# Attention logits moved to split F32R operands with the causal mask added last, value products merged, and SBUF buffers trimmed to make room

A Trainium2 kernel in Tile, reviewed for correctness before it was run.

## The reference

~~~python
import jax, jax.numpy as jnp
from jax import lax
import numpy as np
D_MODEL = 1024
BATCH = 1
SEQ = 256
DEPTH = 2
N_A = DEPTH // 2
N_B = DEPTH - N_A
M_HEADS = 4
M_DQK = 128
M_DV = D_MODEL // M_HEADS
M_CHUNK = 64
M_SPLITS = [M_HEADS * M_DQK, 2 * M_HEADS * M_DQK, 2 * M_HEADS * M_DQK + M_HEADS * M_DV,
            2 * M_HEADS * M_DQK + 2 * M_HEADS * M_DV, 2 * M_HEADS * M_DQK + 2 * M_HEADS * M_DV + M_HEADS]
M_IN = 2 * M_HEADS * M_DQK + 2 * M_HEADS * M_DV + 2 * M_HEADS
A_HEADS = 8
A_DH = D_MODEL // A_HEADS
ROT_DIM = A_DH // 4
ROPE_THETA = 500000.0
MOBA_BLOCK = 256
MOBA_TOPK = 3
Q_BLOCK = 128
D_FF = 2816
CONV_W = 3
EPS = 1e-6
kernel_name = 'yoco_mlstm_moba_convffn'
def rmsnorm(x, g):
    xf = x.astype(jnp.float32)
    y = xf * lax.rsqrt(jnp.mean(xf * xf, axis=-1, keepdims=True) + EPS)
    return (y * g.astype(jnp.float32)).astype(x.dtype)
def rope_tables(s_len):
    pos = jnp.arange(s_len, dtype=jnp.float32)
    inv = ROPE_THETA ** (-jnp.arange(0, ROT_DIM, 2, dtype=jnp.float32) / ROT_DIM)
    ang = pos[:, None] * inv[None, :]
    return jnp.cos(ang), jnp.sin(ang)
def apply_partial_rope(t, cos, sin):
    half = ROT_DIM // 2
    t1, t2, rest = t[..., :half], t[..., half:ROT_DIM], t[..., ROT_DIM:]
    c = cos[None, :, None, :].astype(t.dtype)
    s = sin[None, :, None, :].astype(t.dtype)
    return jnp.concatenate([t1 * c - t2 * s, t2 * c + t1 * s, rest], axis=-1)
def mlstm_chunkwise(q, k, v, i_pre, f_pre):
    b_, s_, h_, dk = q.shape
    nc = s_ // M_CHUNK
    def to_chunks(t):
        t = t.astype(jnp.float32).reshape((b_, nc, M_CHUNK, h_) + t.shape[3:])
        return jnp.moveaxis(jnp.moveaxis(t, 1, 0), 3, 2)
    qc, kc, vc = to_chunks(q), to_chunks(k), to_chunks(v)
    ic = to_chunks(i_pre)
    lfc = to_chunks(jax.nn.log_sigmoid(f_pre.astype(jnp.float32)))
    tri = jnp.tril(jnp.ones((M_CHUNK, M_CHUNK), dtype=bool))
    def step(carry, inp):
        c_st, n_st, m_st = carry
        qb, kb, vb, ib, lfb = inp
        bcum = jnp.cumsum(lfb, axis=-1)
        dmat = jnp.where(tri, bcum[..., :, None] - bcum[..., None, :] + ib[..., None, :], -jnp.inf)
        inter = bcum + m_st[..., None]
        m_t = jnp.maximum(inter, jnp.max(dmat, axis=-1))
        w_inter = jnp.exp(inter - m_t)
        s = jnp.einsum('bhtd,bhsd->bhts', qb, kb) * jnp.exp(dmat - m_t[..., None])
        num = w_inter[..., None] * jnp.einsum('bhtd,bhde->bhte', qb, c_st) + jnp.einsum('bhts,bhse->bhte', s, vb)
        den = w_inter * jnp.einsum('bhtd,bhd->bht', qb, n_st) + jnp.sum(s, axis=-1)
        h = num / jnp.maximum(jnp.abs(den), jnp.exp(-m_t))[..., None]
        b_last = bcum[..., -1]
        g = b_last[..., None] - bcum + ib
        m_new = jnp.maximum(b_last + m_st, jnp.max(g, axis=-1))
        decay = jnp.exp(b_last + m_st - m_new)
        wk = jnp.exp(g - m_new[..., None])[..., None] * kb
        c_new = decay[..., None, None] * c_st + jnp.einsum('bhsd,bhse->bhde', wk, vb)
        n_new = decay[..., None] * n_st + jnp.sum(wk, axis=-2)
        return (c_new, n_new, m_new), h
    dv = v.shape[-1]
    init = (jnp.zeros((b_, h_, dk, dv), jnp.float32), jnp.zeros((b_, h_, dk), jnp.float32),
            jnp.zeros((b_, h_), jnp.float32))
    _, hs = lax.scan(step, init, (qc, kc, vc, ic, lfc))
    return jnp.transpose(hs, (1, 0, 3, 2, 4)).reshape(b_, s_, h_, dv)
def mlstm_mixer(x, norm_g, w_in, b_gates, h_norm_g, w_out):
    b_, s_, _ = x.shape
    u = rmsnorm(x, norm_g) @ w_in
    q, k, v, o, gi, gf = jnp.split(u, M_SPLITS, axis=-1)
    q = q.reshape(b_, s_, M_HEADS, M_DQK) * (M_DQK ** -0.5)
    k = k.reshape(b_, s_, M_HEADS, M_DQK)
    v = v.reshape(b_, s_, M_HEADS, M_DV)
    i_pre = gi.astype(jnp.float32) + b_gates[0]
    f_pre = gf.astype(jnp.float32) + b_gates[1]
    h = mlstm_chunkwise(q, k, v, i_pre, f_pre)
    h = rmsnorm(h, h_norm_g.reshape(M_HEADS, M_DV)).reshape(b_, s_, M_HEADS * M_DV)
    h = h * jax.nn.sigmoid(o.astype(jnp.float32))
    return h.astype(x.dtype) @ w_out
def conv_ffn(x, norm_g, w_up, conv_w, conv_b, w_down):
    s_ = x.shape[1]
    u = rmsnorm(x, norm_g) @ w_up
    up = jnp.pad(u, ((0, 0), (CONV_W - 1, 0), (0, 0)))
    c = conv_b + up[:, 0:s_] * conv_w[0]
    for j in range(1, CONV_W):
        c = c + up[:, j:j + s_] * conv_w[j]
    val, gate = jnp.split(c, 2, axis=-1)
    return (jax.nn.silu(gate) * val) @ w_down
def shared_kv(x, norm_g, w_kv, k_norm_g, cos, sin):
    b_, s_, _ = x.shape
    kv = rmsnorm(x, norm_g) @ w_kv
    k, v = jnp.split(kv, 2, axis=-1)
    k = apply_partial_rope(rmsnorm(k.reshape(b_, s_, A_HEADS, A_DH), k_norm_g), cos, sin)
    v = v.reshape(b_, s_, A_HEADS, A_DH)
    nb = -(-s_ // MOBA_BLOCK)
    pad = nb * MOBA_BLOCK - s_
    k = jnp.pad(k, ((0, 0), (0, pad), (0, 0), (0, 0)))
    v = jnp.pad(v, ((0, 0), (0, pad), (0, 0), (0, 0)))
    kb = k.reshape(b_, nb, MOBA_BLOCK, A_HEADS, A_DH).transpose(0, 3, 1, 2, 4)
    vb = v.reshape(b_, nb, MOBA_BLOCK, A_HEADS, A_DH).transpose(0, 3, 1, 2, 4)
    kmean = jnp.mean(kb.astype(jnp.float32), axis=3).astype(kb.dtype)
    return kb, vb, kmean
def moba_mixer(x, norm_g, w_q, q_norm_g, w_o, kb, vb, kmean, cos, sin):
    b_, s_, _ = x.shape
    q = (rmsnorm(x, norm_g) @ w_q).reshape(b_, s_, A_HEADS, A_DH)
    q = apply_partial_rope(rmsnorm(q, q_norm_g), cos, sin) * (A_DH ** -0.5)
    q = q.transpose(0, 2, 1, 3)
    nb = kb.shape[2]
    n_topk = min(MOBA_TOPK, nb)
    bidx = jnp.arange(b_)[:, None, None, None]
    hidx = jnp.arange(A_HEADS)[None, :, None, None]
    n_sel = n_topk * MOBA_BLOCK
    def attend_block(qi):
        start = qi * Q_BLOCK
        cur = start // MOBA_BLOCK
        qb = lax.dynamic_slice_in_dim(q, start, Q_BLOCK, axis=2)
        gate = jnp.einsum('bhqd,bhnd->bhqn', qb, kmean).astype(jnp.float32)
        gate = jnp.where(jnp.arange(nb) < cur, gate, -jnp.inf)
        _, sel = lax.top_k(gate, n_topk)
        sel_valid = jnp.arange(n_topk) < cur
        kg = kb[bidx, hidx, sel]
        vg = vb[bidx, hidx, sel]
        l_sel = jnp.einsum('bhqd,bhqjkd->bhqjk', qb, kg).astype(jnp.float32)
        l_sel = jnp.where(sel_valid[:, None], l_sel, -jnp.inf).reshape(b_, A_HEADS, Q_BLOCK, n_sel)
        ko = lax.dynamic_index_in_dim(kb, cur, axis=2, keepdims=False)
        vo = lax.dynamic_index_in_dim(vb, cur, axis=2, keepdims=False)
        l_own = jnp.einsum('bhqd,bhkd->bhqk', qb, ko).astype(jnp.float32)
        qpos = start + jnp.arange(Q_BLOCK)
        kpos = cur * MOBA_BLOCK + jnp.arange(MOBA_BLOCK)
        l_own = jnp.where(kpos[None, :] <= qpos[:, None], l_own, -jnp.inf)
        p = jax.nn.softmax(jnp.concatenate([l_sel, l_own], axis=-1), axis=-1).astype(vb.dtype)
        p_sel = p[..., :n_sel].reshape(b_, A_HEADS, Q_BLOCK, n_topk, MOBA_BLOCK)
        p_own = p[..., n_sel:]
        return jnp.einsum('bhqjk,bhqjkd->bhqd', p_sel, vg) + jnp.einsum('bhqk,bhkd->bhqd', p_own, vo)
    o = lax.map(attend_block, jnp.arange(s_ // Q_BLOCK))
    o = o.transpose(1, 0, 3, 2, 4).reshape(b_, s_, A_HEADS * A_DH)
    return o @ w_o
def setup_inputs(seed: int = 0) -> dict:
    key = jax.random.key(seed)
    ks = jax.random.split(key, 20)
    f32 = jnp.float32
    def w(k, shape, fan_in, scale=1.0):
        return jax.random.normal(k, shape, f32) * (scale * fan_in ** -0.5)
    def gain(k, shape):
        return 1.0 + 0.05 * jax.random.normal(k, shape, f32)
    res_scale = (2 * DEPTH) ** -0.5
    gate_base = jnp.stack([jnp.zeros((M_HEADS,), f32), jnp.linspace(3.0, 6.0, M_HEADS, dtype=f32)])
    return {
        'x': jax.random.normal(ks[0], (BATCH, SEQ, D_MODEL), f32),
        'a_norm': gain(ks[1], (N_A, D_MODEL)),
        'a_w_in': w(ks[2], (N_A, D_MODEL, M_IN), D_MODEL),
        'a_b_gates': gate_base[None] + 0.1 * jax.random.normal(ks[3], (N_A, 2, M_HEADS), f32),
        'a_h_norm': gain(ks[4], (N_A, M_HEADS * M_DV)),
        'a_w_out': w(ks[5], (N_A, D_MODEL, D_MODEL), D_MODEL, res_scale),
        'kv_norm': gain(ks[6], (D_MODEL,)),
        'w_kv': w(ks[7], (D_MODEL, 2 * D_MODEL), D_MODEL),
        'k_norm': gain(ks[8], (A_DH,)),
        'b_norm': gain(ks[9], (N_B, D_MODEL)),
        'b_w_q': w(ks[10], (N_B, D_MODEL, D_MODEL), D_MODEL),
        'b_q_norm': gain(ks[11], (N_B, A_DH)),
        'b_w_o': w(ks[12], (N_B, D_MODEL, D_MODEL), D_MODEL, res_scale),
        'f_norm': gain(ks[13], (DEPTH, D_MODEL)),
        'f_w_up': w(ks[14], (DEPTH, D_MODEL, 2 * D_FF), D_MODEL),
        'f_conv_w': w(ks[15], (DEPTH, CONV_W, 2 * D_FF), CONV_W),
        'f_conv_b': 0.02 * jax.random.normal(ks[16], (DEPTH, 2 * D_FF), f32),
        'f_w_down': w(ks[17], (DEPTH, D_FF, D_MODEL), D_FF, res_scale),
    }
def reference(x, a_norm, a_w_in, a_b_gates, a_h_norm, a_w_out, kv_norm, w_kv, k_norm,
              b_norm, b_w_q, b_q_norm, b_w_o, f_norm, f_w_up, f_conv_w, f_conv_b, f_w_down):
    cos, sin = rope_tables(x.shape[1])
    h = x
    kb = vb = kmean = None
    for l in range(DEPTH):
        if l < N_A:
            h = h + mlstm_mixer(h, a_norm[l], a_w_in[l], a_b_gates[l], a_h_norm[l], a_w_out[l])
        else:
            j = l - N_A
            h = h + moba_mixer(h, b_norm[j], b_w_q[j], b_q_norm[j], b_w_o[j], kb, vb, kmean, cos, sin)
        h = h + conv_ffn(h, f_norm[l], f_w_up[l], f_conv_w[l], f_conv_b[l], f_w_down[l])
        if l == N_A - 1:
            kb, vb, kmean = shared_kv(h, kv_norm, w_kv, k_norm, cos, sin)
    return h
_drawn_inputs = setup_inputs
def setup_inputs(seed=0):
    import zlib
    import numpy as np
    out = dict(_drawn_inputs(seed))
    spreads = {}
    factors = {'a_h_norm': 4.074,
     'kv_norm': 8.0,
     'k_norm': 8.0,
     'b_norm': 8.0,
     'b_q_norm': 8.0,
     'f_conv_b': 5.018}
    for name, (base, spread) in spreads.items():
        noise = np.random.default_rng([zlib.crc32(name.encode()), seed]).standard_normal(out[name].shape)
        drawn = base * np.exp(spread * noise) if base else spread * noise
        out[name] = __import__('jax').numpy.asarray(drawn.astype(out[name].dtype))
    for name, factor in factors.items():
        out[name] = (out[name] * factor).astype(out[name].dtype)
    return out
~~~

## The kernel before

This version passed the check below.

~~~python
import math
from contextlib import ExitStack
import numpy as np
import concourse.bass as bass
import concourse.tile as tile
from concourse import mybir
from concourse._compat import with_exitstack
from concourse.masks import make_identity
F32 = mybir.dt.float32
F32R = mybir.dt.float32r
BF16 = mybir.dt.bfloat16
AF = mybir.ActivationFunctionType
OP = mybir.AluOpType
AX = mybir.AxisListType
P = 128
D = 1024
S = 256
KD = D // P
NT = S // P
FF = 2816
KF = FF // P
MH = 4
MQ = 128
MV = 256
AH = 8
DH = 128
ROT = 32
HALF = 16
EPS = 1e-6
BIG = 1e30
L = 2
DEFER = 3
AHEAD = 2
GROUP = 4
HOLD = 4
WARM = 8
WHOLE = 6
PIECES = 2
C_KVNORM, C_BNORM, C_FNORM, C_HN = 0, 8, 16, 32
C_KG, C_QG = 40, 41
C_CW = 42
C_CB = C_CW + L * 3 * 2 * KF
N_PAR = C_CB + L * 2 * KF
C_WG, C_ANORM = 0, KD * 2 * MH
N_FIRST = C_ANORM + KD
R_G, R_KG, R_QG = 0, 2 * MH, 2 * MH + ROT
N_ROW = 2 * MH + 2 * ROT
class Once:
    def __init__(self, make):
        self.make, self.made = make, None
    def __call__(self):
        if self.made is None:
            self.made = self.make()
        return self.made
def mix(steps, items=()):
    items, now = list(items), 0.0
    for cost, step in steps:
        while items and items[0][0] <= now:
            items.pop(0)[1]()
        step()
        now += cost
    for _, item in items:
        item()
@with_exitstack
def yoco_kernel(ctx: ExitStack, tc: tile.TileContext, A, out):
    nc = tc.nc
    ctx.enter_context(tc.manual_schedule(engines={mybir.EngineType.PE}))
    const = ctx.enter_context(tc.tile_pool(name="const", bufs=1))
    keep = ctx.enter_context(tc.tile_pool(name="keep", bufs=1))
    wraw = ctx.enter_context(tc.tile_pool(name="wraw", bufs=3))
    wsp = ctx.enter_context(tc.tile_pool(name="wsp", bufs=4))
    work = ctx.enter_context(tc.tile_pool(name="work", bufs=2))
    pacc = ctx.enter_context(tc.tile_pool(name="pacc", bufs=5, space=bass.MemoryType.PSUM))
    pmis = ctx.enter_context(tc.tile_pool(name="pmis", bufs=3, space=bass.MemoryType.PSUM))
    hT = keep.tile([P, KD, S], F32, name="hT")
    fst = const.tile([P, N_FIRST], F32, name="fst")
    par = const.tile([P, N_PAR], F32, name="par")
    row = const.tile([P, N_ROW], F32, name="row")
    rope = const.tile([P, NT, 2, ROT], F32, name="rope")
    raw0 = wraw.tile([P, 2048], F32, name="raw")
    nc.sync.dma_start(hT[:, 0], A["xT"][:, 0])
    nc.sync.dma_start(fst, A["first"])
    nc.sync.dma_start(hT[:, 1], A["xT"][:, 1])
    for j in range(4):
        c = slice(j * 512, (j + 1) * 512)
        nc.sync.dma_start(raw0[:, c], A["w_kq"][0, :, c])
        if j < 3:
            k = slice(2 * j + 2, 2 * j + 4)
            nc.sync.dma_start(hT[:, k], A["xT"][:, k])
    raw1 = wraw.tile([P, 2048], F32, name="raw")
    for j in range(2):
        c = slice(j * 1024, (j + 1) * 1024)
        nc.sync.dma_start(raw1[:, c], A["w_kq"][1, :, c])
        if j == 0:
            nc.sync.dma_start(row, A["row"].to_broadcast([P, N_ROW]))
    wgs = wsp.tile([P, 2048], F32R, name="hi")[:, :KD * P]
    mhalf = const.tile([P, 8], F32, name="mhalf")
    nc.gpsimd.memset(mhalf, -0.5)
    nc.scalar.activation(const.tile([P, 1], F32, name="tables"), mhalf[:, :1], AF.Exp)
    warm = const.tile([P, 512], BF16, name="warm")
    nc.vector.memset(warm, 0.0)
    for j in range(WARM):
        ps = pmis.tile([P, 512], F32, name="mis")
        nc.tensor.matmul(ps, warm[:, :P], warm, start=True, stop=True)
    nc.gpsimd.memset(wgs.bitcast(F32), 0.0)
    ident = const.tile([P, P], F32, name="ident")
    make_identity(nc, ident)
    both8 = const.tile([P, 2 * MH], F32, name="both8")
    nc.gpsimd.tensor_tensor(out=both8, in0=ident[:, :2 * MH], in1=ident[:, 2 * MH:4 * MH], op=OP.add)
    sel = const.tile([P, MH, P], F32, name="sel")
    nc.gpsimd.memset(sel, 0.0)
    nc.gpsimd.affine_select(out=sel, in_=sel, pattern=[[-1, MH], [0, P]],
                            compare_op=OP.not_equal, fill=1.0, base=0, channel_multiplier=1)
    tri = const.tile([P, S], F32, name="tri")
    nc.gpsimd.memset(tri, 1.0)
    nc.gpsimd.affine_select(out=tri[:, :P], in_=tri[:, :P], pattern=[[1, P]],
                            compare_op=OP.is_ge, fill=0.0, base=0, channel_multiplier=-1)
    cmask = const.tile([P, S], F32, name="cmask")
    nc.gpsimd.memset(cmask, 0.0)
    nc.gpsimd.affine_select(out=cmask[:, :P], in_=cmask[:, :P], pattern=[[1, P]],
                            compare_op=OP.is_ge, fill=BIG, base=0, channel_multiplier=-1)
    identb = const.tile([P, P], BF16, name="identb")
    nc.gpsimd.tensor_copy(identb, ident)
    amaskf = const.tile([P, S], F32, name="amaskf")
    nc.gpsimd.memset(amaskf, 0.0)
    nc.gpsimd.affine_select(out=amaskf[:, P:], in_=amaskf[:, P:], pattern=[[-1, P]],
                            compare_op=OP.is_ge, fill=-BIG, base=0, channel_multiplier=1)
    amask = const.tile([P, S], BF16, name="amask")
    nc.gpsimd.tensor_copy(amask, amaskf)
    def unit(src, length, raw=None, pieces=PIECES):
        if raw is None:
            raw = wraw.tile([P, 2048], F32, name="raw")[:, :length]
            nc.sync.dma_start(raw, src)
        hi = wsp.tile([P, 2048], F32R, name="hi")[:, :length]
        lo = wsp.tile([P, 2048], F32R, name="lo")[:, :length]
        for j in range(pieces):
            c = slice(j * length // pieces, (j + 1) * length // pieces)
            nc.scalar.activation(hi[:, c], raw[:, c], AF.Copy)
            nc.vector.tensor_tensor(lo[:, c], raw[:, c], hi[:, c].bitcast(F32), OP.subtract)
        return hi, lo
    def split(hi, lo, src, g=None):
        if g is None:
            nc.scalar.activation(hi, src, AF.Copy)
            nc.vector.tensor_tensor(lo, src, hi.bitcast(F32), OP.subtract)
        else:
            nc.scalar.activation(hi, src, AF.Copy, scale=g)
            nc.vector.scalar_tensor_tensor(lo, src, g, hi.bitcast(F32), op0=OP.mult, op1=OP.subtract)
    def operand(pool, name, n):
        ts = [pool.tile([P, 2 * S], F32R, name=f"{name}{k}") for k in range(n)]
        return [t[:, :S] for t in ts], [t[:, S:] for t in ts], ts
    setA = operand(keep, "xa", KD)
    setB = operand(keep, "xb", KD)
    sqacc = keep.tile([P, S], F32, name="sqacc")
    def squares(k, eng):
        if k == 0:
            nc.scalar.activation(sqacc, hT[:, k], AF.Square)
        else:
            sq = work.tile([P, S], F32, name="sq")
            nc.scalar.activation(sq, hT[:, k], AF.Square)
            eng.tensor_tensor(out=sqacc, in0=sqacc, in1=sq, op=OP.add)
    def feed(k, gains):
        for col, (xh, xl, _) in gains:
            split(xh[k], xl[k], hT[:, k], par[:, col + k:col + k + 1])
        squares(k, nc.vector if k == KD - 1 else nc.gpsimd)
    class Rstd:
        def sums(self):
            ps = pmis.tile([P, 512], F32, name="mis")
            for t in range(NT):
                nc.tensor.matmul(ps[:, t:t + 1], sqacc[:, t * P:(t + 1) * P], tri[:, P:P + 1], start=True, stop=True)
            ms = work.tile([P, NT], F32, name="ms")
            nc.vector.tensor_scalar(ms, ps[:, :NT], 1.0 / D, EPS, op0=OP.mult, op1=OP.add)
            self.rc = work.tile([P, NT], F32, name="rc")
            nc.gpsimd.tensor_tensor(out=self.rc, in0=ms, in1=mhalf[:, :NT], op=OP.pow)
        def row(self):
            pb = pmis.tile([P, 512], F32, name="mis")
            for t in range(NT):
                nc.tensor.transpose(pb[:, t * P:(t + 1) * P], self.rc[:, t:t + 1].to_broadcast([P, P]), ident)
            self.rB = work.tile([P, S], F32, name="rB")
            nc.scalar.activation(self.rB, pb[:, :S], AF.Copy)
    def steps_w(ps, w, at, x, ks, kall, done=None, apart=True, alone=(True, True)):
        xh, xl, both = x
        def one(k):
            (hi, lo), p = w(), ps()
            c = slice(at(k), at(k) + P)
            last = k == kall - 1
            def high():
                if not apart:
                    for n, xs in enumerate((xh, xl)):
                        nc.tensor.matmul(p[:, :S], hi[:, c], xs[k], start=alone[0] and k == 0 and n == 0,
                                         stop=alone[1] and last and n == 1)
                    return
                nc.tensor.matmul(p, hi[:, c], both[k], start=k == 0, stop=last)
            if k == 0:
                high()
            nc.tensor.matmul(p[:, :S], lo[:, c], xh[k], start=False, stop=False)
            if k > 0:
                high()
            if last and done is not None:
                done(p)
        return [(0.32, lambda k=k: one(k)) for k in ks]
    def steps_x(t, units, x, done):
        xh, xl, _ = x
        ts = slice(t * P, (t + 1) * P)
        ps = Once(acc)
        def one(k):
            (hi, lo), p = units[k // 4](), ps()
            c = slice((k % 4) * 512, (k % 4 + 1) * 512)
            nc.tensor.matmul(p, xh[k][:, ts], hi[:, c], start=k == 0, stop=False)
            nc.tensor.matmul(p, xh[k][:, ts], lo[:, c], start=False, stop=False)
            nc.tensor.matmul(p, xl[k][:, ts], hi[:, c], start=False, stop=k == KD - 1)
            if k == KD - 1:
                done(t, p)
        return [(0.64, lambda k=k: one(k)) for k in range(KD)]
    def block_x(src, first, x, done):
        u = [Once(lambda j=j: unit(src[first + j], 2048)) for j in range(2)]
        return [s for t in range(NT) for s in steps_x(t, u, x, done)]
    def acc():
        return pacc.tile([P, 512], F32, name="acc")
    def whole(ps):
        y = work.tile([P, S], F32, name="whole", bufs=WHOLE)
        nc.scalar.activation(y, ps[:, S:], AF.Copy)
        nc.vector.tensor_tensor(y, ps[:, :S], y, OP.add)
        return y
    def mis():
        return pmis.tile([P, 512], F32, name="mis")
    def residual(n, ps, gains, apart=True):
        nc.vector.tensor_tensor(hT[:, n], ps[:, :S], hT[:, n], OP.add)
        if apart:
            nc.vector.tensor_tensor(hT[:, n], ps[:, S:], hT[:, n], OP.add)
        if gains is None:
            nc.sync.dma_start(out[:, n, :], hT[:, n])
        else:
            feed(n, gains)
    def project_out(src, x, gains, items):
        w = [Once(lambda u=u: unit(src[u], 2048)) for u in range(4)]
        ps = [Once(acc) for n in range(KD)]
        def st(n, ks):
            return steps_w(ps[n], w[n // 2], lambda k: k * 256 + (n % 2) * P, x, ks, KD,
                           lambda p: residual(n, p, gains, False), False)
        mix([s for n in range(GROUP) for s in st(n, range(KD // 2))], items)
        mix([s for n in range(GROUP) for s in st(n, range(KD // 2, KD))])
        for n in range(GROUP, KD):
            mix(st(n, range(KD)))
    def conv_ffn(l, gains):
        r = Rstd()
        with tc.tile_pool(name=f"ffn{l}", bufs=1, reuse_waits="tile") as fp, \
                tc.tile_pool(name=f"ffw{l}", bufs=2, reuse_waits="tile") as fw:
            act = operand(fp, "f", KF)
            ah, al, _ = act
            def conv(u, c):
                w = [par[:, C_CW + (l * 3 + j) * 2 * KF + c:][:, :1] for j in range(3)]
                b = par[:, C_CB + l * 2 * KF + c:][:, :1]
                y = fw.tile([P, S], F32, name="y", bufs=4)
                nc.scalar.activation(y, u, AF.Identity, bias=b, scale=w[2])
                for j in (1, 0):
                    d = 2 - j
                    nc.vector.scalar_tensor_tensor(y[:, d:], u[:, :S - d], w[j], y[:, d:],
                                                   op0=OP.mult, op1=OP.add)
                return y
            def finish(i, ps):
                if i < DEFER:
                    u = [work.tile([P, S], F32, name="whole", bufs=WHOLE) for half in range(2)]
                    for half in range(2):
                        nc.vector.tensor_tensor(u[half], ps()[:, half * S:(half + 1) * S], r.rB, OP.mult)
                else:
                    u = [whole(ps[half]()) for half in range(2)]
                y = [conv(u[half], half * KF + i) for half in range(2)]
                sg = fw.tile([P, S], F32, name="sg", bufs=2)
                nc.scalar.activation(sg, y[1], AF.Silu)
                a = fw.tile([P, S], F32, name="a", bufs=2)
                nc.gpsimd.tensor_tensor(out=a, in0=sg, in1=y[0], op=OP.mult)
                nc.scalar.activation(ah[i], a, AF.Copy)
                nc.gpsimd.tensor_tensor(out=al[i], in0=a, in1=ah[i].bitcast(F32), op=OP.subtract)
            def rescale():
                r.row()
                g0 = C_FNORM + l * KD
                for k in range(KD):
                    xs = fw.tile([P, S], F32, name="xs", bufs=4)
                    nc.vector.scalar_tensor_tensor(xs, hT[:, k], par[:, g0 + k:g0 + k + 1], r.rB,
                                                   op0=OP.mult, op1=OP.mult)
                    nc.scalar.activation(setB[0][k], xs, AF.Copy)
                    nc.gpsimd.tensor_tensor(out=setB[1][k], in0=xs, in1=setB[0][k].bitcast(F32), op=OP.subtract)
            def pair(i, ks):
                def place(half):
                    return ps[i][half] if i >= DEFER else lambda: ps[i]()[:, half * S:(half + 1) * S]
                return [s for half in range(2)
                        for s in steps_w(place(half), w[i], lambda k, half=half: k * 256 + half * P,
                                         setB if i >= DEFER else setA, ks, KD, apart=i >= DEFER,
                                         alone=(i >= DEFER or half == 0, i >= DEFER or half == 1))]
            w = [Once(lambda i=i: unit(A["w_up"][l, i], 2048)) for i in range(KF)]
            ps = [Once(acc) if i < DEFER else [Once(acc) for half in range(2)] for i in range(KF)]
            mix([s for k in range(KD) for i in range(AHEAD) for s in pair_k(pair, i, k)],
                [(4.4, r.sums), (6.0, rescale)])
            for i in range(AHEAD):
                finish(i, ps[i])
            for i in range(AHEAD, KF):
                mix(pair(i, range(KD)))
                finish(i, ps[i])
            wd = [Once(lambda i=i: unit(A["w_down"][l, i], 11 * P)) for i in range(2 * KD)]
            pd = [Once(acc) for n in range(KD)]
            def down(n, ks):
                apart = gains is not None or n < KD - 1
                return [s for k in ks for s in
                        steps_w(pd[n], wd[2 * n + k // 11], lambda q: (q % 11) * P, act, [k], KF,
                                lambda p: residual(n, p, gains, apart), apart)]
            for ks in (range(KF // 2), range(KF // 2, KF)):
                for n in range(HOLD):
                    mix(down(n, ks))
            for n in range(HOLD, KD):
                mix(down(n, range(KF)))
    def pair_k(pair, i, k):
        return pair(i, [k])
    wgv = wgs.rearrange("p (k m) -> p k m", k=KD)
    split(wgv[:, :, :2 * MH], wgv[:, :, 2 * MH:4 * MH],
          fst[:, :KD * 2 * MH].rearrange("p (k m) -> p k m", k=KD))
    for k in range(KD):
        split(setA[0][k], setA[1][k], hT[:, k], fst[:, C_ANORM + k:C_ANORM + k + 1])
    for k in range(KD):
        sq = work.tile([P, S], F32, name="sq") if k > 0 else sqacc
        nc.gpsimd.tensor_tensor(out=sq, in0=hT[:, k], in1=hT[:, k], op=OP.mult)
        if k > 0:
            nc.vector.tensor_tensor(sqacc, sqacc, sq, OP.add)
    with tc.tile_pool(name="mls", bufs=1, reuse_waits="tile") as mp, \
            tc.tile_pool(name="mlw", bufs=2, reuse_waits="tile") as mw:
        r = Rstd()
        psg = acc()
        grow = []
        lf = mp.tile([P, NT, MH], F32, name="lf")
        gs = mp.tile([P, NT, 2 * MH], F32, name="gs")
        fc = mp.tile([P, NT, MH], F32, name="fc")
        av = mp.tile([P, NT, MH], F32, name="av")
        em = mp.tile([P, NT, MH], F32, name="em")
        mxs = [mp.tile([P, P + S], F32, name="mx0"), mp.tile([MH, P + S], F32, name="mx1")]
        mx = [t[:MH] for t in mxs]
        nc.gpsimd.memset(mxs[0], 0.0)
        nc.gpsimd.memset(mx[1][:, :P], 0.0)
        mrow = mxs[0][:, P:]
        mh = mp.tile([P, S], F32R, name="mh")
        ml = mp.tile([P, S], F32R, name="ml")
        selr = mp.tile([P, MH, P], F32R, name="selr")
        for z in (mh, ml):
            nc.gpsimd.memset(z.bitcast(F32), 0.0)
        nc.scalar.activation(selr, sel, AF.Copy)
        E = [mp.tile([P, 384], F32, name=f"E{h}") for h in range(MH)]
        def gates():
            pt = mis()
            for t in range(NT):
                nc.tensor.matmul(pt[:, t * 2 * MH:(t + 1) * 2 * MH], grow[0][:, t * P:(t + 1) * P], both8,
                                 start=True, stop=True)
            for t in range(NT):
                nc.vector.scalar_tensor_tensor(gs[:, t], pt[:, t * 2 * MH:(t + 1) * 2 * MH], r.rc[:, t:t + 1],
                                               row[:, R_G:R_G + 2 * MH], op0=OP.mult, op1=OP.add)
            fg = gs[:, :, MH:]
            nc.vector.scalar_tensor_tensor(lf, fg, -1.0, fg, op0=OP.mult, op1=OP.min)
            nc.scalar.activation(lf, lf, AF.Exp)
            nc.scalar.activation(lf, lf, AF.Ln, bias=1.0)
            nc.vector.scalar_tensor_tensor(lf, fg, 0.0, lf, op0=OP.min, op1=OP.subtract)
        def sums_f():
            pf = mis()
            nc.tensor.matmul(pf[:, :MH], tri[:, :P], lf[:, 0], start=True, stop=True)
            nc.tensor.matmul(pf[:, MH:2 * MH], tri[:, P:], lf[:, 0], start=True, stop=False)
            nc.tensor.matmul(pf[:, MH:2 * MH], tri[:, :P], lf[:, 1], start=False, stop=True)
            nc.scalar.activation(fc.rearrange("p t h -> p (t h)"), pf[:, :NT * MH], AF.Copy)
            nc.gpsimd.tensor_tensor(out=av, in0=gs[:, :, :MH], in1=fc, op=OP.subtract)
        def maxima():
            pa = mis()
            for t in range(NT):
                nc.tensor.transpose(pa[:MH, t * P:(t + 1) * P], av[:, t], ident)
            nc.vector.tensor_scalar(mx[0][:, P:], pa[:MH, :S], 0.0, None, op0=OP.max)
            src = 0
            for step in range(8):
                d = 1 << step
                nc.vector.tensor_tensor(mx[1 - src][:, P:], mx[src][:, P:],
                                        mx[src][:, P - d:P + S - d], OP.max)
                src = 1 - src
            split(mh[:MH], ml[:MH], mrow[:MH])
        def floors():
            pc = mis()
            for t in range(NT):
                nc.tensor.transpose(pc[:, t * P:(t + 1) * P], mrow[:, t * P:(t + 1) * P], ident)
            nc.vector.tensor_tensor(em, pc[:, :S].rearrange("p (t h) -> p t h", t=NT)[:, :, :MH], fc, OP.add)
            nc.scalar.activation(em, em, AF.Exp, scale=-1.0)
        def decay(h):
            mb = mis()[:, :S]
            nc.tensor.matmul(mb, selr[:, h], mh, start=True, stop=False)
            nc.tensor.matmul(mb, selr[:, h], ml, start=False, stop=True)
            e = E[h]
            nc.vector.scalar_tensor_tensor(e[:, :S], mb, av[:, 0, h:h + 1], cmask,
                                           op0=OP.subtract, op1=OP.max)
            nc.vector.scalar_tensor_tensor(e[:, S:], mb[:, P:], av[:, 1, h:h + 1], cmask[:, :P],
                                           op0=OP.subtract, op1=OP.max)
            nc.scalar.activation(e, e, AF.Exp, scale=-1.0)
        kq = [mp.tile([P, S], F32, name=f"kq{j}") for j in range(2 * MH)]
        wk = [Once(lambda u=u: unit(A["w_kq"][u], 2048, *((raw0, 4), (raw1, 2), (), ())[u])) for u in range(4)]
        pk = [Once(acc) for j in range(2 * MH)]
        def kq_done(j):
            nc.vector.tensor_tensor(kq[j], whole(pk[j]()), r.rB, OP.mult)
        def kq_steps(j):
            return steps_w(pk[j], wk[j // 2], lambda k: k * 256 + (j % 2) * P, setA, range(KD), KD,
                           (lambda p: kq_done(j)) if j > 2 else None)
        def row_done():
            r.row()
            for j in range(3):
                kq_done(j)
        def gate_step(k):
            nc.tensor.matmul(psg, wgs[:, k * P:(k + 1) * P], setA[2][k], start=k == 0, stop=k == KD - 1)
            if k == KD - 1:
                grow.append(whole(psg))
        sg = [(0.22, lambda k=k: gate_step(k)) for k in range(KD)]
        s0, s1 = kq_steps(0), kq_steps(1)
        mix([s for k in range(KD) for s in (sg[k], s0[k], s1[k])])
        mix(kq_steps(2)[:1])
        nc.sync.dma_start(par, A["par"])
        mix(kq_steps(2)[1:] + [s for j in range(3, 8) for s in kq_steps(j)],
            [(1.5, r.sums), (3.2, gates), (3.2, row_done), (9.6, sums_f), (14.0, maxima)])
        PT = [[mp.tile([P, 384], F32R, name=f"PT{h}{j}") for j in range(2)] for h in range(MH)]
        def scores(h):
            ps = mis()
            kT, qT = kq[h], kq[MH + h]
            nc.tensor.matmul(ps[:, :S], kT[:, :P], qT, start=True, stop=True)
            nc.tensor.matmul(ps[:, S:384], kT[:, P:], qT[:, P:], start=True, stop=True)
            nc.vector.scalar_tensor_tensor(E[h], ps[:, :384], MQ ** -0.5, E[h], op0=OP.mult, op1=OP.mult)
            hi, lo = PT[h]
            nc.scalar.activation(hi, E[h], AF.Copy)
            nc.gpsimd.tensor_tensor(out=lo, in0=E[h], in1=hi.bitcast(F32), op=OP.subtract)
        V = [[mp.tile([P, MH, MV + 2], F32R, name=f"V{t}{j}") for j in range(2)] for t in range(NT)]
        for t in range(NT):
            for j in range(2):
                nc.gpsimd.memset(V[t][j][:, :, MV:].bitcast(F32), 0.0)
            nc.gpsimd.memset(V[t][0][:, :, MV:MV + 1].bitcast(F32), 1.0)
        def v_done(nb):
            def done(t, ps):
                hi, lo = (v[:, 2 * nb:2 * nb + 2, :MV] for v in V[t])
                p = ps.rearrange("p (h d) -> p h d", h=2)
                nc.scalar.activation(hi, p, AF.Copy, scale=r.rc[:, t:t + 1])
                nc.vector.scalar_tensor_tensor(lo, p, r.rc[:, t:t + 1], hi.bitcast(F32),
                                               op0=OP.mult, op1=OP.subtract)
            return done
        hs = {}
        ssh = mp.tile([P, MH, NT], F32, name="ssh")
        rh = mp.tile([P, MH, NT], F32, name="rh")
        def head(h, t):
            pn = mis()[:, :MV + 2]
            cs = [slice(0, P)] if t == 0 else [slice(P, S), slice(S, 384)]
            for j, c in enumerate(cs):
                for n, (x, v) in enumerate(((0, 0), (0, 1), (1, 0))):
                    nc.tensor.matmul(pn, PT[h][x][:, c], V[j][v][:, h], start=j == 0 and n == 0,
                                     stop=j == t and n == 2)
            pn = pn[:, :MV + 1]
            dn = mw.tile([P, 1], F32, name="dn")
            nc.vector.tensor_scalar(dn, pn[:, MV:], -1.0, em[:, t, h:h + 1],
                                    op0=OP.mult, op1=OP.max)
            nc.vector.tensor_tensor(dn, pn[:, MV:], dn, OP.max)
            nc.vector.reciprocal(dn, dn)
            y = kq[t * MH + h]
            nc.scalar.activation(y, pn[:, :MV], AF.Copy, scale=dn)
            junk = mw.tile([P, MV], F32, name="junk")
            nc.scalar.activation(junk, y, AF.Square, accum_out=ssh[:, h, t:t + 1])
            hs[h, t] = y
            if t == NT - 1:
                nc.vector.tensor_scalar(rh[:, h], ssh[:, h], 1.0 / MV, EPS, op0=OP.mult, op1=OP.add)
                nc.gpsimd.tensor_tensor(out=rh[:, h], in0=rh[:, h], in1=mhalf[:, :NT], op=OP.pow)
        def o_done(nb):
            def done(t, ps):
                og = mw.tile([P, 512], F32, name="og")
                nc.scalar.activation(og, ps, AF.Sigmoid, scale=r.rc[:, t:t + 1])
                for h in (2 * nb, 2 * nb + 1):
                    y = hs[h, t]
                    nc.vector.scalar_tensor_tensor(y, y, rh[:, h, t:t + 1], og[:, (h % 2) * MV:(h % 2 + 1) * MV],
                                                   op0=OP.mult, op1=OP.mult)
            return done
        def turn(h):
            pt = pmis.tile([P, 2, S], F32, name="mis")
            for t in range(NT):
                for j in range(2):
                    nc.tensor.transpose(pt[:, j, t * P:(t + 1) * P], hs[h, t][:, j * P:(j + 1) * P], ident)
            for j in range(2):
                n = 2 * h + j
                split(setB[0][n], setB[1][n], pt[:, j], par[:, C_HN + n:C_HN + n + 1])
        def at(t0, dt, fn, args):
            return [(t0 + dt * i, lambda a=a: fn(*a)) for i, a in enumerate(args)]
        mix(block_x(A["w_vo"], 0, setA, v_done(0)))
        nc.sync.dma_start(rope, A["rope"])
        mix(block_x(A["w_vo"], 2, setA, v_done(1)),
            at(1.8, 0.6, decay, [(h,) for h in range(MH)]) + [(4.2, floors)]
            + at(5.1, 1.2, scores, [(h,) for h in range(MH)]))
        mix(block_x(A["w_vo"], 4, setA, o_done(0)), at(0.9, 1.05, head, [(h, t) for h in range(MH) for t in range(NT)]))
        mix(block_x(A["w_vo"], 6, setA, o_done(1)), at(2.6, 1.3, turn, [(0,), (1,)]))
        project_out(A["w_out"], setB, [(C_FNORM, setA)], at(2.8, 1.3, turn, [(2,), (3,)]))
    tab = const.tile([P, 2, NT, 2, ROT], F32, name="tab")
    gcol = const.tile([P, 2], F32, name="gcol")
    nc.gpsimd.tensor_copy(gcol, par[:, C_KG:C_KG + 2])
    nc.gpsimd.memset(gcol[:ROT], 1.0)
    for i in range(2):
        g = row[:, R_KG + i * ROT:R_KG + (i + 1) * ROT]
        nc.gpsimd.tensor_tensor(out=tab[:, i, :, 0], in0=rope[:, :, 0], op=OP.mult,
                                in1=g[:, None].to_broadcast([P, NT, ROT]))
        for a in range(2):
            ha, hb = slice(a * HALF, (a + 1) * HALF), slice((1 - a) * HALF, (2 - a) * HALF)
            nc.gpsimd.tensor_tensor(out=tab[:, i, :, 1, ha], in0=rope[:, :, 1, ha], op=OP.mult,
                                    in1=g[:, None, hb].to_broadcast([P, NT, HALF]))
    conv_ffn(0, [(C_KVNORM, setA), (C_BNORM, setB)])
    with tc.tile_pool(name="att", bufs=1, reuse_waits="tile") as mp, \
            tc.tile_pool(name="atw", bufs=2, reuse_waits="tile") as mw:
        r = Rstd()
        kqT = [mp.tile([P, AH, S], F32, name=nm) for nm in ("kT", "qT")]
        kT, qT = kqT
        ys = {}
        cq = mp.tile([P, NT, 2, 4], F32, name="cq")
        ncq = mp.tile([P, NT, 2, 4], F32, name="ncq")
        def heads(i, nb):
            def done(t, ps):
                y = mw.tile([P, 4, DH], F32, name=f"y{t}")
                yf = y.rearrange("p h d -> p (h d)")
                nc.scalar.activation(yf, ps, AF.Copy, scale=r.rc[:, t:t + 1])
                sq = mw.tile([P, 4, DH], F32, name="sq4")
                nc.scalar.activation(sq.rearrange("p h d -> p (h d)"), yf, AF.Square)
                def factor():
                    ss = mw.tile([P, 4], F32, name="ss")
                    nc.vector.tensor_reduce(ss, sq, AX.X, OP.add)
                    nc.vector.tensor_scalar(ss, ss, 1.0 / DH, EPS, op0=OP.mult, op1=OP.add)
                    c = mw.tile([P, 4], F32, name="c")
                    nc.gpsimd.tensor_tensor(out=c, in0=ss, in1=mhalf[:, :4], op=OP.pow)
                    return c
                if i == 0:
                    c = factor()
                    nc.vector.tensor_tensor(y, y, c[:, :, None].to_broadcast([P, 4, DH]), OP.mult)
                r1 = mw.tile([P, 4, 2, HALF], F32, name="r1")
                r2 = mw.tile([P, 4, 2, HALF], F32, name="r2")
                y2 = y[:, :, :ROT].rearrange("p h (a b) -> p h a b", a=2)
                cs = tab[:, i, t, 0, :].rearrange("p (a b) -> p a b", a=2)[:, None].to_broadcast([P, 4, 2, HALF])
                nc.vector.tensor_tensor(r1, y2, cs, OP.mult)
                for a in range(2):
                    sn = tab[:, i, t, 1, a * HALF:(a + 1) * HALF][:, None].to_broadcast([P, 4, HALF])
                    nc.vector.tensor_tensor(r2[:, :, a], y2[:, :, 1 - a], sn, OP.mult)
                nc.vector.tensor_tensor(y2, r1, r2, OP.add)
                if i == 1:
                    c = factor()
                    nc.vector.tensor_scalar(cq[:, t, nb], c, DH ** -0.5, None, op0=OP.mult)
                    nc.vector.tensor_scalar(ncq[:, t, nb], c, -(DH ** -0.5), None, op0=OP.mult)
                ys[i, nb, t] = y
            return done
        def turn(i, nb, t):
            pt = pmis.tile([P, 4, P], F32, name="mis")
            for h in range(4):
                nc.tensor.transpose(pt[:, h], ys[i, nb, t][:, h], ident)
            nc.scalar.activation(kqT[i][:, 4 * nb:4 * nb + 4, t * P:(t + 1) * P], pt, AF.Copy,
                                 scale=gcol[:, i:i + 1])
        prs = [mp.tile([P, 384], F32, name=f"pr{h}") for h in range(AH)]
        TS = ((0, slice(0, P)), (1, slice(P, 384)))
        def logits(h):
            ps = acc()
            nc.tensor.matmul(ps[:, :P], identb, amask[:, P:], start=True, stop=False)
            nc.tensor.matmul(ps[:, :P], qT[:, h, :P], kT[:, h, :P], start=False, stop=True)
            nc.tensor.matmul(ps[:, P:384], identb, amask, start=True, stop=False)
            nc.tensor.matmul(ps[:, P:384], qT[:, h, P:], kT[:, h], start=False, stop=True)
            pr = prs[h]
            st = mw.tile([P, 4, NT], F32, name="st")
            for t, c in TS:
                nc.vector.tensor_reduce(st[:, 0, t:t + 1], ps[:, c], AX.X, OP.max)
            nc.vector.tensor_tensor(st[:, 1], st[:, 0], ncq[:, :, h // 4, h % 4], OP.mult)
            for t, c in TS:
                nc.scalar.activation(pr[:, c], ps[:, c], AF.Exp, bias=st[:, 1, t:t + 1],
                                     scale=cq[:, t, h // 4, h % 4:h % 4 + 1], accum_out=st[:, 2, t:t + 1])
            nc.vector.reciprocal(st[:, 3], st[:, 2])
            for t, c in TS:
                nc.vector.tensor_scalar(pr[:, c], pr[:, c], st[:, 3, t:t + 1], None, op0=OP.mult)
        def turn_p(h):
            pt = mis()
            for j in range(3):
                nc.tensor.transpose(pt[:, j * P:(j + 1) * P], prs[h][:, j * P:(j + 1) * P], ident)
            nc.scalar.activation(prs[h], pt[:, :384], AF.Copy)
        V = [mp.tile([P, D], F32, name=f"V{t}") for t in range(NT)]
        def v_done(nb):
            return lambda t, ps: nc.scalar.activation(
                V[t][:, nb * 512:(nb + 1) * 512], ps, AF.Copy, scale=r.rc[:, t:t + 1])
        def values(h):
            po, pT = mis(), prs[h]
            hc = slice(h * DH, (h + 1) * DH)
            nc.tensor.matmul(po[:, :P], V[0][:, hc], pT[:, :P], start=True, stop=True)
            nc.tensor.matmul(po[:, P:S], V[0][:, hc], pT[:, P:S], start=True, stop=False)
            nc.tensor.matmul(po[:, P:S], V[1][:, hc], pT[:, S:], start=False, stop=True)
            split(setB[0][h], setB[1][h], po[:, :S])
        def it(t, fn, *a):
            return (t, lambda: fn(*a))
        W = A["w_kqv"]
        mix(block_x(W, 0, setA, heads(0, 0)), [it(4.4, r.sums)])
        mix(block_x(W, 2, setA, heads(0, 1)), [it(3.5, turn, 0, 0, 0), it(8.5, turn, 0, 0, 1)])
        mix(block_x(W, 4, setB, heads(1, 0)), [it(3.5, turn, 0, 1, 0), it(8.5, turn, 0, 1, 1), it(9.2, turn, 1, 0, 0)])
        mix(block_x(W, 6, setB, heads(1, 1)),
            [it(4.5, turn, 1, 0, 1)] + [it(6.0 + 1.2 * h, logits, h) for h in range(4)])
        mix(block_x(W, 8, setA, v_done(0)),
            [it(0.5, turn, 1, 1, 0), it(1.0, turn_p, 0), it(2.2, turn_p, 1), it(3.6, turn_p, 2),
             it(4.8, turn_p, 3), it(5.2, turn, 1, 1, 1)] + [it(6.2 + 1.2 * h, logits, 4 + h) for h in range(4)])
        mix(block_x(W, 10, setA, v_done(1)),
            [it(1.0 + h, values, h) for h in range(4)] + [it(5.0 + h, turn_p, 4 + h) for h in range(4)])
        project_out(A["w_o"], setB, [(C_FNORM + KD, setA)], [it(1.0 + 0.6 * h, values, 4 + h) for h in range(4)])
    conv_ffn(1, None)
def _cols(w):
    k, n = w.shape
    return w.reshape(k // P, P, n // 256, 256).transpose(2, 1, 0, 3).reshape(n // 256, P, -1)
def _rows(w):
    k, n = w.shape
    return w.reshape(2, 4, P, n // 512, 512).transpose(3, 0, 2, 1, 4).reshape(n // 256, P, 2048)
def _layout(i):
    f = np.float32
    q, k, v, o = 512, 512, 1024, 1024
    w = i["a_w_in"][0]
    wq, wk, wv, wo = w[:, :512], w[:, 512:1024], w[:, 1024:2048], w[:, 2048:3072]
    wg = w[:, 3072:3080]
    col = lambda a: a.reshape(-1, P).T
    par = [col(i["kv_norm"]), col(i["b_norm"][0]), col(i["f_norm"]), col(i["a_h_norm"][0]),
           col(i["k_norm"]), col(i["b_q_norm"][0]), col(i["f_conv_w"]), col(i["f_conv_b"])]
    pos = np.arange(S, dtype=f)
    inv = np.float32(500000.0) ** (-np.arange(0, ROT, 2, dtype=f) / np.float32(ROT))
    ang = pos[:, None] * inv[None, :]
    c, s = np.cos(ang), np.sin(ang)
    rope = np.stack([np.concatenate([c, c], 1), np.concatenate([-s, s], 1)], 1)
    up = []
    for l in range(L):
        u = i["f_w_up"][l].reshape(KD, P, 2, KF, P)
        up.append(u.transpose(3, 1, 0, 2, 4).reshape(KF, P, 2048))
    dn = []
    for l in range(L):
        d = i["f_w_down"][l].reshape(2, 11, P, KD, P)
        dn.append(d.transpose(3, 0, 2, 1, 4).reshape(2 * KD, P, 11 * P))
    wkv = i["w_kv"]
    arrays = {
        "xT": i["x"][0].T.reshape(KD, P, S).transpose(1, 0, 2),
        "first": np.concatenate([wg.reshape(KD, P, 8).transpose(1, 0, 2).reshape(P, -1),
                                 col(i["a_norm"][0])], 1),
        "par": np.concatenate(par, 1),
        "row": np.concatenate([i["a_b_gates"][0].reshape(-1), i["k_norm"][:ROT], i["b_q_norm"][0, :ROT]])[None],
        "rope": rope.astype(f).reshape(NT, P, 2, ROT).transpose(1, 0, 2, 3),
        "w_kq": np.concatenate([_cols(wk), _cols(wq)]),
        "w_vo": np.concatenate([_rows(wv), _rows(wo)]),
        "w_out": _cols(i["a_w_out"][0]),
        "w_kqv": np.concatenate([_rows(wkv[:, :D]), _rows(i["b_w_q"][0]), _rows(wkv[:, D:])]),
        "w_o": _cols(i["b_w_o"][0]),
        "w_up": np.stack(up),
        "w_down": np.stack(dn),
    }
    return {n: np.ascontiguousarray(a) for n, a in arrays.items()}
def kernel(**inputs):
    import concourse.bacc as _bacc
    from concourse.bass_utils import run_bass_kernel_spmd as _run
    arrays = _layout({n: np.asarray(a) for n, a in inputs.items()})
    nc = _bacc.Bacc("TRN2", target_bir_lowering=False, num_devices=1)
    aps = {n: nc.dram_tensor(n, a.shape, mybir.dt.from_np(a.dtype), kind="ExternalInput").ap()
           for n, a in arrays.items()}
    out = nc.dram_tensor("outT", (P, KD, S), F32, kind="ExternalOutput").ap()
    with tile.TileContext(nc, schedule_with_timeline_sim=True) as tc:
        yoco_kernel(tc, aps, out)
    r = _run(nc, [arrays], core_ids=[0])
    o = r.results[0]["outT"]
    return o.transpose(2, 1, 0).reshape(1, S, D)
~~~

## The change

The attention keys and queries are kept as high and low F32R parts, so each logits block becomes three F32R matmuls instead of one full fp32 matmul. The causal mask shrinks to one 128×128 diagonal tile that is accumulated at the end of each block, and the two V[0] products in `values` become one 256-column matmul. The doubled key and query storage is paid for by fewer `whole`, `rB` and `sq4` buffers, a smaller mask, and by moving `sel` and `cmask` into the scoped mLSTM pool.

~~~diff
--- before.py
+++ after.py
@@ -33,9 +33,9 @@
 AHEAD = 2
 GROUP = 4
 HOLD = 4
 WARM = 8
-WHOLE = 6
+WHOLE = 4
 PIECES = 2
 C_KVNORM, C_BNORM, C_FNORM, C_HN = 0, 8, 16, 32
 C_KG, C_QG = 40, 41
 C_CW = 42
@@ -106,27 +106,19 @@
     ident = const.tile([P, P], F32, name="ident")
     make_identity(nc, ident)
     both8 = const.tile([P, 2 * MH], F32, name="both8")
     nc.gpsimd.tensor_tensor(out=both8, in0=ident[:, :2 * MH], in1=ident[:, 2 * MH:4 * MH], op=OP.add)
-    sel = const.tile([P, MH, P], F32, name="sel")
-    nc.gpsimd.memset(sel, 0.0)
-    nc.gpsimd.affine_select(out=sel, in_=sel, pattern=[[-1, MH], [0, P]],
-                            compare_op=OP.not_equal, fill=1.0, base=0, channel_multiplier=1)
     tri = const.tile([P, S], F32, name="tri")
     nc.gpsimd.memset(tri, 1.0)
     nc.gpsimd.affine_select(out=tri[:, :P], in_=tri[:, :P], pattern=[[1, P]],
                             compare_op=OP.is_ge, fill=0.0, base=0, channel_multiplier=-1)
-    cmask = const.tile([P, S], F32, name="cmask")
-    nc.gpsimd.memset(cmask, 0.0)
-    nc.gpsimd.affine_select(out=cmask[:, :P], in_=cmask[:, :P], pattern=[[1, P]],
-                            compare_op=OP.is_ge, fill=BIG, base=0, channel_multiplier=-1)
     identb = const.tile([P, P], BF16, name="identb")
     nc.gpsimd.tensor_copy(identb, ident)
-    amaskf = const.tile([P, S], F32, name="amaskf")
+    amaskf = const.tile([P, P], F32, name="amaskf")
     nc.gpsimd.memset(amaskf, 0.0)
-    nc.gpsimd.affine_select(out=amaskf[:, P:], in_=amaskf[:, P:], pattern=[[-1, P]],
+    nc.gpsimd.affine_select(out=amaskf, in_=amaskf, pattern=[[-1, P]],
                             compare_op=OP.is_ge, fill=-BIG, base=0, channel_multiplier=1)
-    amask = const.tile([P, S], BF16, name="amask")
+    amask = const.tile([P, P], BF16, name="amask")
     nc.gpsimd.tensor_copy(amask, amaskf)
     def unit(src, length, raw=None, pieces=PIECES):
         if raw is None:
             raw = wraw.tile([P, 2048], F32, name="raw")[:, :length]
@@ -174,9 +166,9 @@
         def row(self):
             pb = pmis.tile([P, 512], F32, name="mis")
             for t in range(NT):
                 nc.tensor.transpose(pb[:, t * P:(t + 1) * P], self.rc[:, t:t + 1].to_broadcast([P, P]), ident)
-            self.rB = work.tile([P, S], F32, name="rB")
+            self.rB = work.tile([P, S], F32, name="rB", bufs=1)
             nc.scalar.activation(self.rB, pb[:, :S], AF.Copy)
     def steps_w(ps, w, at, x, ks, kall, done=None, apart=True, alone=(True, True)):
         xh, xl, both = x
         def one(k):
@@ -322,8 +314,16 @@
             nc.vector.tensor_tensor(sqacc, sqacc, sq, OP.add)
     with tc.tile_pool(name="mls", bufs=1, reuse_waits="tile") as mp, \
             tc.tile_pool(name="mlw", bufs=2, reuse_waits="tile") as mw:
         r = Rstd()
+        sel = mp.tile([P, MH, P], F32, name="sel")
+        nc.gpsimd.memset(sel, 0.0)
+        nc.gpsimd.affine_select(out=sel, in_=sel, pattern=[[-1, MH], [0, P]],
+                                compare_op=OP.not_equal, fill=1.0, base=0, channel_multiplier=1)
+        cmask = mp.tile([P, S], F32, name="cmask")
+        nc.gpsimd.memset(cmask, 0.0)
+        nc.gpsimd.affine_select(out=cmask[:, :P], in_=cmask[:, :P], pattern=[[1, P]],
+                                compare_op=OP.is_ge, fill=BIG, base=0, channel_multiplier=-1)
         psg = acc()
         grow = []
         lf = mp.tile([P, NT, MH], F32, name="lf")
         gs = mp.tile([P, NT, 2 * MH], F32, name="gs")
@@ -502,19 +502,19 @@
     conv_ffn(0, [(C_KVNORM, setA), (C_BNORM, setB)])
     with tc.tile_pool(name="att", bufs=1, reuse_waits="tile") as mp, \
             tc.tile_pool(name="atw", bufs=2, reuse_waits="tile") as mw:
         r = Rstd()
-        kqT = [mp.tile([P, AH, S], F32, name=nm) for nm in ("kT", "qT")]
-        kT, qT = kqT
+        kqT = [[mp.tile([P, AH, S], F32R, name=f"{nm}T{part}") for part in ("h", "l")] for nm in ("k", "q")]
+        (kh, kl), (qh, ql) = kqT
         ys = {}
         cq = mp.tile([P, NT, 2, 4], F32, name="cq")
         ncq = mp.tile([P, NT, 2, 4], F32, name="ncq")
         def heads(i, nb):
             def done(t, ps):
                 y = mw.tile([P, 4, DH], F32, name=f"y{t}")
                 yf = y.rearrange("p h d -> p (h d)")
                 nc.scalar.activation(yf, ps, AF.Copy, scale=r.rc[:, t:t + 1])
-                sq = mw.tile([P, 4, DH], F32, name="sq4")
+                sq = mw.tile([P, 4, DH], F32, name="sq4", bufs=1)
                 nc.scalar.activation(sq.rearrange("p h d -> p (h d)"), yf, AF.Square)
                 def factor():
                     ss = mw.tile([P, 4], F32, name="ss")
                     nc.vector.tensor_reduce(ss, sq, AX.X, OP.add)
@@ -543,18 +543,20 @@
         def turn(i, nb, t):
             pt = pmis.tile([P, 4, P], F32, name="mis")
             for h in range(4):
                 nc.tensor.transpose(pt[:, h], ys[i, nb, t][:, h], ident)
-            nc.scalar.activation(kqT[i][:, 4 * nb:4 * nb + 4, t * P:(t + 1) * P], pt, AF.Copy,
-                                 scale=gcol[:, i:i + 1])
+            hi, lo = (x[:, 4 * nb:4 * nb + 4, t * P:(t + 1) * P] for x in kqT[i])
+            split(hi, lo, pt, gcol[:, i:i + 1])
         prs = [mp.tile([P, 384], F32, name=f"pr{h}") for h in range(AH)]
         TS = ((0, slice(0, P)), (1, slice(P, 384)))
         def logits(h):
             ps = acc()
-            nc.tensor.matmul(ps[:, :P], identb, amask[:, P:], start=True, stop=False)
-            nc.tensor.matmul(ps[:, :P], qT[:, h, :P], kT[:, h, :P], start=False, stop=True)
-            nc.tensor.matmul(ps[:, P:384], identb, amask, start=True, stop=False)
-            nc.tensor.matmul(ps[:, P:384], qT[:, h, P:], kT[:, h], start=False, stop=True)
+            for t, c in TS:
+                q = slice(t * P, (t + 1) * P)
+                keys = slice(0, (t + 1) * P)
+                for n, (x, y) in enumerate(((qh, kh), (qh, kl), (ql, kh))):
+                    nc.tensor.matmul(ps[:, c], x[:, h, q], y[:, h, keys], start=n == 0, stop=False)
+                nc.tensor.matmul(ps[:, c.stop - P:c.stop], identb, amask, start=False, stop=True)
             pr = prs[h]
             st = mw.tile([P, 4, NT], F32, name="st")
             for t, c in TS:
                 nc.vector.tensor_reduce(st[:, 0, t:t + 1], ps[:, c], AX.X, OP.max)
@@ -576,10 +578,9 @@
                 V[t][:, nb * 512:(nb + 1) * 512], ps, AF.Copy, scale=r.rc[:, t:t + 1])
         def values(h):
             po, pT = mis(), prs[h]
             hc = slice(h * DH, (h + 1) * DH)
-            nc.tensor.matmul(po[:, :P], V[0][:, hc], pT[:, :P], start=True, stop=True)
-            nc.tensor.matmul(po[:, P:S], V[0][:, hc], pT[:, P:S], start=True, stop=False)
+            nc.tensor.matmul(po[:, :S], V[0][:, hc], pT[:, :S], start=True, stop=False)
             nc.tensor.matmul(po[:, P:S], V[1][:, hc], pT[:, S:], start=False, stop=True)
             split(setB[0][h], setB[1][h], po[:, :S])
         def it(t, fn, *a):
             return (t, lambda: fn(*a))
~~~

## The check

The check is the build for the chip, then a run in the instruction-level simulator with its race detector on. The run must end, and the outputs must be finite and agree with the reference within bounds. The ways it can end:

A. it passes
B. a data race: two accesses to the same memory (SBUF, PSUM or DRAM) that nothing orders, a PSUM bank conflict among them
C. a semaphore race: a wait that different increments can meet, or an increment or clear that is not ordered with a wait and can change what the wait sees
D. deadlock or hang: instructions wait on each other for ever, whether the build finds the cycle, the simulator stops, or the run times out
E. NaN or inf turns up in an output or on the way
F. wrong values: finite, but they differ from the reference by more than the check allows
G. a read of memory that was never written or still holds another tile's data, or an access out of bounds
H. the build refuses the kernel: no space, an operand or instruction that the hardware rules do not allow, or a check of the builder such as low-precision accumulation
I. the chip stops the program with an error

## The review, before the run

**SBUF space (least trusted).** Per-partition bytes after the change, with small tiles padded to 32 B:
- const is about 7424, and keep is 41984 (`hT` 8192, `xa` and `xb` 32768, `sqacc` 1024).
- wraw is 24576, wsp is 65536, and work is 7296 (`sq` 2048, `ms` and `rc` 128, `rB` 1024, `whole` 4096).
- The base is therefore 146816.
- att is 53376: four key/query parts 32768, `prs` 12288, `V` 8192, `cq` and `ncq` 128.
- atw is 12480, with `sq4` at 2048.
- The peak is 212672. The Trainium skill (SBUF page) gives about 208 KiB usable, which is 212992.

It fits with at most 320 B to spare. The old peak, in the FFN, was about 211072, so capacity is known only down to that figure. A few hidden constants of 32 B each would still fit. mls grows by 3072 to 59840 and the FFN pools need 57344; both are under the 66176 left.

**Slots.**
- `WHOLE = 4`: `grow` stays live until `gates` at 3.2. `row_done` follows at the same time and takes three more slots. `kq_done(3)` comes at about 4.8 and reuses `grow`'s slot, whose reading matmuls are already earlier in PE order. The FFN holds two at a time.
- `rB` with `bufs=1`: one `row()` per mLSTM or FFN phase. The attention phase uses only `rc`, and the last readers (`kq_done(7)`, `finish(2)`) come long before the next write.
- `sq4` with `bufs=1`: written and reduced inside one `done`. The next Square waits on a DVE reduce that needs no later PE work.
- `turn` holds a `mis` bank until both ACT and DVE have read it. Neither waits on later PE work, so three banks suffice.

**PSUM in `logits`.** The t=0 group writes columns 0:128 and closes. The t=1 `start` then clears the written-bits of the whole bank but not the data, as the skill's PSUM page says. No t=0 matmul follows, so nothing is lost. The t=1 start covers 128:384 and the mask adds to 256:384, whose bits are set. Its `stop` covers only part of the group, but the unchanged deferred FFN pair already sets `stop` on one half of a bank and reads both. The DVE reductions come after all matmuls in program order, and Tile serializes accesses to the bank.

**Mask.** `amaskf` is fully memset. `affine_select` keeps p−j≥0, so `amask[q, key]` is −1e30 above the diagonal. `ps[:, c.stop - P:c.stop]` is 0:128 for t=0 and 256:384 for t=1, exactly the diagonal blocks. The dropped half of the mask was zero. Masked logits stay finite at −1e30 and their exponent gives 0.

**`values`.** `pT[:, :S]` holds keys 0–127 for all 256 queries, so one product with `V[0]` fills `po[:, :S]`. The second matmul adds keys 128–255 to queries 128–255 with bits set.

**Operands.** `split(hi, lo, pt, gcol...)` writes both parts as F32R, as the other F32R operands are. The DVE instruction takes one PSUM tensor and one SBUF tensor. Shapes are [P,4,128] throughout. The order `(kh, kl), (qh, ql)` matches `kqT[i]`, with i=0 for keys. The t=0 moving width is 128, an even width.

**Order of producers.** `logits(0..3)` start at 6.0 after `turn(1,0,1)` at 4.5. `logits(4..7)` start at 6.2 after `turn(1,1,1)` at 5.2. Both key turns are traced earlier.

**Numerics.** The gains of 8 make logits of order 64, so their error matters. The three terms omit only low×low, as the q and k projections already do. The added error should be comparable to what those projections carry.

**Moved constants.** `sel` is read only by the `selr` copy and `cmask` only by `decay`, both inside the mls scope. `tab` and `gcol` are unchanged.

Chances: A 83%, B 2%, C 1%, D 2%, E 1%, F 3%, G 1%, H 6%, I 1%.
Forecast: A.

## The result

The version passed the check. It also gave the right result on a Trainium2 chip.

## Which parts matter

Each of these was run through the same check:

- the change without its part at lines 110 to 128 (from `sel = const.tile([P, MH, P], F32, name="sel")`) of the kernel before: was refused by the build ("AssertionError: matmul output free dimension mismatch: expected 256 (rhs free dimension), but got 128 /   line 599, in yoco_kernel: mix(block_x(W, 6, setB, heads(1, 1)), /   line 59, in mix: items.pop(0)[1]()")
- the change without its part at lines 553 to 581 (from `nc.tensor.matmul(ps[:, :P], identb, amask[:, P:], start=True, stop=Fal`) of the kernel before: was refused by the build ("AssertionError: matmul output free dimension mismatch: expected 0 (rhs free dimension), but got 128 /   line 590, in yoco_kernel: mix(block_x(W, 6, setB, heads(1, 1)), /   line 59, in mix: items.pop(0)[1]()")

## Why

**Space.** The riskiest place is SBUF, because keys and queries now take four tiles of 8192 B per partition instead of two. By the sizes in the code, doubling them in the old layout would put the attention phase at 205248 + 16384 = 221632 B. The trims give back 8960 B:
- 3840 B from const: `sel`, `cmask`, and half of `amaskf` and of `amask`.
- 3072 B from work: `WHOLE = 4` and `name="rB", bufs=1`.
- 2048 B from `name="sq4", bufs=1`.

The result is 212672 B against about 208 KiB usable. By this count, leaving out the trim of `sel`, `cmask`, `amaskf`, `rB`, `whole` or `sq4` alone would overflow, since each is worth more than the at most 320 B left. None of those was run. The pass shows only that the final layout fits, not that the count is exact to the byte.

**Fewer slots.**
- In the mLSTM phase `grow` takes one `whole` slot and `row_done` the next three. `kq_done(3)` comes back to the first slot at step 15 (4.8), after `gates` at 3.2 has traced the matmuls that read `grow`.
- The single `rB` is written once per mLSTM or FFN phase. Its last readers, `kq_done(7)` and `finish(2)`, stand before the next `row()`. Attention uses only `r.rc`.
- `sq4` is written and reduced within one `done`, so the holder's reader always precedes the next writer in code.

**Mask and logits.** `amask` is now the diagonal block only, and `ps[:, c.stop - P:c.stop]` places it at 0:128 for t=0 and 256:384 for t=1. Both left-out runs bear on this pairing:
- With the old 256-column mask under the new `logits`, the build stops: "expected 256 (rhs free dimension), but got 128". That is the mask matmul, whose output is 128 columns wide.
- With the new mask under the old `logits`, `amask[:, P:]` is empty: "expected 0 (rhs free dimension), but got 128".

So mask and user had to change together. Both runs stop at that first mismatch and say nothing about space, slots or accuracy. The second would next have met `qT`, which the change no longer defines (by reading; not run).

**Accumulation.** In each `logits` block only n == 0 has `start=True`; the later products and the mask add to columns that matmul has already written. The t=1 start clears written-bits in the same bank, but the t=0 group has no matmul left, and its data stays. Interleaving the two blocks' matmuls would have let the t=1 start turn a later t=0 add into an overwrite (not run). In `values`, the first matmul writes all of `po[:, :S]`, and the second adds keys 128–255 to `po[:, P:S]`. A `start=True` on the second would have dropped the first keys for queries 128–255 (not run).

**Numerics.** `split(hi, lo, pt, gcol[:, i:i + 1])` keeps the remainder, itself stored as F32R, and of the four products `((qh, kh), (qh, kl), (ql, kh))` leaves out low×low, the same form `steps_x` already uses. The passing check and the right chip result show that it suffices. The margin is not shown, and whether fewer terms would do was not run.

**Order.** `logits(0..3)` start at 6.0, after `turn` of (1,0,1) at 4.5. `logits(4..7)` start at 6.2 in the next block, after `turn` of (1,1,1) at 5.2. The key turns stand earlier still.

## On a chip

A simulator pass leaves open whether the hardware's F32R products and PSUM written-bits behave as simulated; the Trainium skill's PSUM page says that a start which clears another group's bits raises no error on the chip, only wrong numbers. Here the version also gave the right result on a Trainium2 chip, and by the code no open group is cleared. For the F32R rounding on hardware that chip result is the evidence, because nothing shown states its width.

## The review in hindsight

The review was right. The deciding step was its SBUF sum: "The peak is 212672", set against about 208 KiB, with at most 320 B to spare. It named space as the least trusted place, and the passing build closed that doubt. Its placement of the mask, "exactly the diagonal blocks", is borne out by the pass; the two left-out runs bear on the width alone, and fail because mask and `logits` were not changed together.

One step is weaker than the rest: "The added error should be comparable to what those projections carry" is an analogy, with no bound on how an error in logits of order 64 passes through the exponent. The outcome supports the conclusion but does not measure it. The chance of 6% for H was a fair reading of so thin a margin.

## What to carry to other kernels

When a change doubles some tiles and trims others to pay for them, add up every pool that is open at the peak, padding included, and compare the sum with the usable bytes per partition. When a mask or other constant shrinks, find every slice of it and match its width to the matmul output it goes into; both left-out runs were refused there. When two accumulation groups share a PSUM bank and quadrant and each has its own `start=True`, check that the first has issued its last matmul before the second one's start.
